# Transformer block: causal attention, gated convolution, cross-attention and MLP

A Trainium2 kernel in Tile, and a series of changes to it. Each change is traced through the code, then its result is given.

Every matrix product is formed from high and low float32r parts: ScalarE rounds the high part, VectorE or GpSimd subtracts the low part, and, outside the attention products, `mm3` accumulates three products in PSUM. A first phase normalises and transposes the token blocks, builds the rotary tables and projects the first head pair; `tc.manual_schedule` keeps the listed engines in code order there. `weave` then interleaves the attention steps of one head pair with the projection steps of the next, and convolution, cross-attention, output projection and MLP follow. Tiles share slots by tag, for example 4 for `P`, 5 for `QK` and `V`, 3 for `qk` and one PSUM bank for `tp`. Tile derives the waits from the order in which the code reads and writes each tile.

## The inputs

The reference program's inputs, by name, type and shape:

~~~text
x: float32 [1, 1024, 1024]
mem: float32 [1, 256, 1024]
positions: int32 [1, 1024]
g_pre_mix: float32 [1, 1024]
g_mem: float32 [1, 1024]
w_in: float32 [1, 1024, 2560]
w_mem_kv: float32 [1, 1024, 512]
conv_w: float32 [1, 3, 256]
g_attn_out: float32 [1, 512]
g_conv_out: float32 [1, 256]
g_xattn_out: float32 [1, 256]
w_out: float32 [1, 1024, 1024]
g_post_mix: float32 [1, 1024]
g_pre_mlp: float32 [1, 1024]
w_up: float32 [1, 1024, 4096]
w_down: float32 [1, 4096, 1024]
g_post_mlp: float32 [1, 1024]
~~~

## The kernel

This version passes the check below. Parts that the changes do not touch are left out, as marked.

~~~python
import math
from contextlib import ExitStack
import numpy as np
import concourse.bass as bass
import concourse.tile as tile
from concourse import mybir
from concourse._compat import with_exitstack
F = mybir.dt.float32
R = mybir.dt.float32r
I = mybir.dt.int32
AF = mybir.ActivationFunctionType
OP = mybir.AluOpType
PE, ACT, DVE, POOL = (getattr(mybir.EngineType, n) for n in ("PE", "Activation", "DVE", "Pool"))
AX = mybir.AxisListType
PSUM = bass.MemoryType.PSUM
DRAM = bass.MemoryType.DRAM
S = 1024
D = 1024
NS = S // 128
KT = D // 128
FF = 4 * D
NM = 256
EPS = 1e-6
BIG = 1e30
TWO_PI = float(np.float32(2.0 * math.pi))
def turns_chunks():
    from fractions import Fraction
    pi = Fraction(31415926535897932384626433832795028841971693993751, 10 ** 49)
    rest = 1 / (2 * pi)
    out = []
    for n in range(5):
        unit = Fraction(1, 2 ** (14 + 12 * n))
        q = rest // unit
        out.append(float(q * unit))
        rest -= q * unit
    return out
@with_exitstack
def hybrid_block(ctx, tc, x, mem, positions, g_pre_mix, g_mem, w_in, w_mem_kv, conv_w, g_attn_out,
                 g_conv_out, g_xattn_out, w_out, g_post_mix, g_pre_mlp, w_up, w_down, g_post_mlp,
                 ident_in, bias_in, invf_in, out):
    nc = tc.nc
    x, mem, w_in, w_mem_kv, conv_w = x[0], mem[0], w_in[0], w_mem_kv[0], conv_w[0]
    w_out, w_up, w_down, out = w_out[0], w_up[0], w_down[0], out[0]
    def pool(name, bufs=1, space=None, side="left"):
        kw = {"space": space} if space is not None else {"side": side, "reuse_waits": "tile"}
        return tc.tile_pool(name=name, bufs=bufs, **kw)
    consts = ctx.enter_context(pool("consts"))
    small = ctx.enter_context(pool("small", 3))
    stg = ctx.enter_context(pool("stage", 5))
    dram = ctx.enter_context(pool("scratch", 1, DRAM))
    ps = ctx.enter_context(pool("psum", 1, PSUM))
    y_d = dram.tile([S, D], F, name="y_d")
    x1_d = dram.tile([S, D], F, name="x1_d")
    def stage(cols=1024, name="stage"):
        return stg.tile([128, cols], F, name=name, tag="stage")
    def bank(tag, bufs, cols=512):
        return ps.tile([128, cols], F, name=tag, tag=tag, bufs=bufs)
    def mm_bank(cols=512):
        return bank("mm", 2, cols)
    def pt_bank():
        return bank("pt", 2)
    def s_bank():
        return bank("sc", 2)
    def ot_bank():
        return bank("ot", 1)
    def tp_bank():
        return bank("tp", 1)
    def copy(o, i, scale=1.0):
        nc.scalar.activation(o, i, AF.Copy, scale=scale)
    def lo_part(lo, src, hi, scale=None):
        if scale is None:
            nc.vector.tensor_sub(lo, src, hi.bitcast(F))
        else:
            nc.vector.scalar_tensor_tensor(lo, src, scale, hi.bitcast(F), op0=OP.mult, op1=OP.subtract)
    def split(hi, lo, src):
        copy(hi, src)
        lo_part(lo, src, hi)
    def mm3(o, a_hi, a_lo, b_hi, b_lo, first, last):
        nc.tensor.matmul(o, a_hi, b_hi, start=first, stop=False)
        nc.tensor.matmul(o, a_hi, b_lo, start=False, stop=False)
        nc.tensor.matmul(o, a_lo, b_hi, start=False, stop=last)
    ident = consts.tile([128, 128], F, name="ident")
    half_neg = consts.tile([128, 1], F, name="half_neg")
    nc.vector.memset(half_neg, -0.5)
    def bcast_load(dst, src_row, n):
        nc.sync.dma_start(dst, bass.AP(tensor=src_row.tensor, offset=src_row.offset, ap=[[0, 128], [1, n]]))
    def gain(src):
        g = gpool.tile([128, 1024], F, name="gain", tag="gain")
        bcast_load(g, src[0], 1024)
        return g
    def rstd(ss, width):
        n = ss.shape[1]
        ms = small.tile([128, n], F, name="ms", tag="ms")
        widths = width if isinstance(width, (list, tuple)) else [width] * n
        i = 0
        while i < n:
            k = i
            while k < n and widths[k] == widths[i]:
                k += 1
            nc.vector.tensor_scalar(ms[:, i:k], ss[:, i:k], 1.0 / widths[i], EPS, op0=OP.mult, op1=OP.add)
            i = k
        r = small.tile([128, n], F, name="rstd", tag="rstd")
        nc.gpsimd.tensor_tensor(r, ms, half_neg.to_broadcast([128, n]), op=OP.pow)
        return r
    def sumsq(acc, src, cols):
        sq = junk.tile([128, 1024], mybir.dt.bfloat16, name="sq", tag="sq")
        nc.scalar.activation(sq[:, :cols], src, AF.Square, accum_out=acc)
    def norm_to(o, src, g, r):
        nc.vector.scalar_tensor_tensor(o, src, r, g, op0=OP.mult, op1=OP.mult)
    def transpose_split(src, hi, lo, col, quads=(0, 1), bank=None):
        for q in quads:
            t = (bank or pt_bank)()
            for i in range(4):
                k = 4 * q + i
                nc.tensor.transpose(t[:, i * 128:(i + 1) * 128], src[:, k * 128:(k + 1) * 128], ident)
            v = t.rearrange("p (k s) -> p k s", k=4)
            split(hi[:, 4 * q:4 * q + 4, col:col + 128], lo[:, 4 * q:4 * q + 4, col:col + 128], v)
    junk = ctx.enter_context(pool("junk", 1))
    hpool = ExitStack()
    ph = hpool.enter_context(pool("hT", 1, side="right"))
    pw = hpool.enter_context(pool("w", 1, side="right"))
    hh = ph.tile([128, KT, S], R, name="hh")
    hl = ph.tile([128, KT, S], R, name="hl")
# ... lines 124 to 129 left out
    U, L = slice(0, 64), slice(64, 128)
    NSETS, NP, NT = 5, 4, 3
    pos = ac.tile([128, NS], I, name="pos")
    invf = ac.tile([128, 32], F, name="invf")
    taps = consts.tile([128, 2, 3], F, name="taps")
    first = consts.tile([128, 1], F, name="first")
    nc.scalar.activation(first, half_neg, AF.Square)
    cos = ac.tile([128, NS, 32], F, name="cos")
    sin = ac.tile([128, NS, 32], F, name="sin")
    XT = {}
    tokens = [x[st * 128:(st + 1) * 128] for st in order] + [mem[t * 128:(t + 1) * 128] for t in range(2)]
    def load_x(n):
        XT[n] = stage(name="xt")
        nc.sync.dma_start(XT[n], tokens[n])
    def load_w(src, c0s, width, n_kt, get=None, later=None, engines=None):
        cols = width * len(c0s)
        engines = engines or [nc.gpsimd]
        res = []
        for k0 in range(0, KT, n_kt):
            if get and k0==0:
                load_gain(0, ac.tile([128, S], F, name="g_pre", tag="bias"), g_pre_mix)
            if get and k0 == KT // 2:
                load_x(1)
                nc.sync.dma_start(pos, positions[0].rearrange("(t p) -> p t", p=128))
                nc.sync.dma_start(invf, bass.AP(tensor=invf_in.tensor, offset=invf_in.offset,
                                                ap=[[0, 128], [1, 32]]))
            raw = get() if get else stage(name="wraw")
            rv = raw[:, :n_kt * cols].rearrange("p (k c) -> p k c", k=n_kt)
            for i, c0 in enumerate(c0s):
                nc.sync.dma_start(rv[:, :, i * width:(i + 1) * width],
                                  src[k0 * 128:(k0 + n_kt) * 128, c0:c0 + width].rearrange(
                                      "(k p) c -> p k c", p=128))
            for k in range(n_kt):
                wt = []
                res.append(wt)
                def cut(rv=rv, k=k, wt=wt, eng=engines[(k0 + k) % len(engines)]):
                    wt.append(pw.tile([128, 384], R, name="wh", tag="wh", bufs=8))
                    wt.append(pw.tile([128, 384], R, name="wl", tag="wl", bufs=8))
                    copy(wt[0][:, :cols], rv[:, k])
                    eng.tensor_sub(wt[1][:, :cols], rv[:, k], wt[0][:, :cols].bitcast(F))
                if later is None:
                    cut()
                else:
                    later.append(cut)
        return res
    def load_w_in(j, **kw):
        return load_w(w_in, [128 * j, 512 + 128 * j, 1024 + 128 * j], 128, 2, **kw)
    ROUND = 1.5 * 2.0 ** 23
    def tables():
        def part(pool_, name, tag, bufs):
            return pool_.tile([128, NS, 32], F, name=name, tag=tag, bufs=bufs)
        A, A2 = part(pp, "tabA", "YT", 2), part(pp, "tabA2", "YT", 2)
        T, Ff = part(pp, "tabT", "yo", 1), part(pp, "tabF", "tmp", 1)
        A1 = rp.tile([128, NS, 32], R, name="tabA1", tag="ra", bufs=1)
        Ii = rp.tile([128, NS, 32], I, name="tabI", tag="rb", bufs=1)
        pf = ac.tile([128, NS], F, name="posf")
# ... lines 186 to 189 left out
        yield v.tensor_copy(pf, pos)
        yield v.tensor_mul(A, pf[:, :, None].to_broadcast(full), invf[:, None, :].to_broadcast(full))
        yield v.tensor_copy(A1, A)
        yield v.tensor_sub(A2, A, a1)
        yield v.tensor_scalar(T, a1, c[4], None, op0=OP.mult)
        for a, k in ((A2, 3), (a1, 3), (A2, 2)):
            yield v.scalar_tensor_tensor(T, a, c[k], T, op0=OP.mult, op1=OP.add)
        for a, k in ((a1, 2), (A2, 1), (a1, 1), (A2, 0), (a1, 0)):
            yield v.tensor_scalar(Ii, a, c[k], None, op0=OP.mult)
            yield v.scalar_tensor_tensor(Ff, a, c[k], Ii, op0=OP.mult, op1=OP.subtract)
            yield v.tensor_add(T, T, Ff)
        def reduce():
            v = nc.vector
            for o, shift in ((sin, 0.0), (cos, 0.25)):
                if shift:
                    v.tensor_scalar(T, T, shift, None, op0=OP.add)
                v.tensor_scalar(Ff, T, ROUND, ROUND, op0=OP.add, op1=OP.subtract)
                v.tensor_sub(o, T, Ff)
                v.tensor_scalar(o, o, 0.5, -0.5, op0=OP.min, op1=OP.max)
        reduces.append(reduce)
    reduces = []
    mt_h, mt_l = [], []
    def x_sums(n):
        ss = small.tile([128, 1], F, name="ss", tag="ss")
        sumsq(ss, XT[n], 1024)
        RS[n] = rstd(ss, D)
    def x_norm(n):
        norm_to(XT[n], XT[n], g_tok[n // NS], RS[n])
    def x_turn(n, q):
        t = pt_bank()
        for i in range(4):
            k = 4 * q + i
            nc.tensor.transpose(t[:, i * 128:(i + 1) * 128], XT[n][:, k * 128:(k + 1) * 128], ident)
        v = t.rearrange("p (k s) -> p k s", k=4)
        if n < NS:
            cl = slice(order[n] * 128, (order[n] + 1) * 128)
            split(hh[:, 4 * q:4 * q + 4, cl], hl[:, 4 * q:4 * q + 4, cl], v)
        else:
            if n == NS:
                mt_h.append(pp.tile([128, 4, 256], R, name="mth", tag="P", bufs=NP))
                mt_l.append(pp.tile([128, 4, 256], R, name="mtl", tag="P", bufs=NP))
            cl = slice((n - NS) * 128, (n - NS + 1) * 128)
            split(mt_h[q][:, :, cl], mt_l[q][:, :, cl], v)
    RS = {}
    XT[0] = stage(name="xt")
    for q in range(2):
        nc.sync.dma_start(XT[0][:, q * 512:(q + 1) * 512], tokens[0][:, q * 512:(q + 1) * 512])
    nc.sync.dma_start(ident, ident_in)
    g_tok = {}
    def load_gain(n, dst, src):
        g_tok[n] = dst
        bcast_load(dst, src[0], 1024)
    cuts = []
    wj = load_w_in(0, get=lambda: pp.tile([128, 1024], F, name="P", tag="P", bufs=NP), later=cuts,
                   engines=[nc.vector, nc.gpsimd])
    QT, VT = {}, {}
    def rope(p, st, eng=None, where=None):
        eng = eng or nc.vector
        qk = p[:, :256].rearrange("p (a b) -> p a b", b=32)
        wa, wb = where or ((rp, "ra"), (rp, "rb"))
        A, B = (t.tile([128, 8, 32], F, name=tag, tag=tag, bufs=1) for t, tag in (wa, wb))
        eng.tensor_mul(A, qk, cos[:, st, None, :].to_broadcast([128, 8, 32]))
        eng.tensor_mul(B, qk, sin[:, st, None, :].to_broadcast([128, 8, 32]))
        q = rp.tile([128, 2, 128], F, name="qk", tag="qk", bufs=3)
        av = A.rearrange("p (a h) b -> p a h b", h=2)
# ... lines 255 to 259 left out
    def proj_steps(j, c, w):
        V, q, banks = [], {}, {}
        def mms(i, k0, k1):
            st = 2 * c + i
            if k0 == 0:
                banks[i] = mm_bank()
                if not V:
                    V.append(kv.tile([128, 2, 2, 128], R, name="V", tag="V", bufs=NSETS))
# ... lines 268 to 276 left out
        def turn():
            tp = tp_bank()
            for t in range(2):
                for i in range(2):
                    nc.tensor.transpose(tp[:, t * 256 + i * 128:t * 256 + (i + 1) * 128], q[i][:, t], ident)
            QT[j, c] = qk_parts(tp)
        steps = []
        cost = 2 * 3 * 160
        if c < 0:
            for k0 in range(0, KT, 2):
                for i in (1, 0):
                    steps.append((cost, lambda i=i, k0=k0: mms(i, k0, k0 + 2)))
        else:
            for i in (1, 0):
                for k0 in range(0, KT, 2):
                    steps.append((cost, lambda i=i, k0=k0: mms(i, k0, k0 + 2)))
        return steps, (4 * 107, turn)
    def run(steps):
        for _, f in steps:
            f()
    def with_cuts(steps, cuts):
        cut = [(0, lambda a=a: [f() for f in a]) for a in [cuts[k:k + 2] for k in range(0, KT, 2)]]
        res = cut[:1]
        for n, step in enumerate(steps):
            res += cut[n + 1:n + 2] + [step]
        return res
    def ahead(f, *args):
        with tc.high_priority(10):
            f(*args)
    def weave(main, fill):
        tm, tf = sum(c for c, _ in main), sum(c for c, _ in fill)
        dm = df = 0.0
        n = 0
        for c, f in main:
            while n < len(fill) and df * tm <= dm * tf:
                fill[n][1]()
                df += fill[n][0]
                n += 1
            f()
            dm += c
        run(fill[n:])
    def hi_lo(T, t):
        copy(T[U, 0], t[U])
        copy(T[L, 1], t[L])
        lo_part(T[L, 0], t[U], T[U, 0])
        lo_part(T[U, 1], t[L], T[L, 1])
    def qk_parts(t, copy=copy):
        T = kv.tile([128, 2, 2, 256], R, name="QK", tag="QK", bufs=NSETS)
        hi_lo(T, t.rearrange("p (n c) -> p n c", n=2))
        K = kv.tile([128, 2, 256], R, name="KS", tag="KS", bufs=NSETS)
        copy(K[U], T[L, :, 1].bitcast(F))
        copy(K[L], T[U, :, 1].bitcast(F))
        return T, K
    def scores(o, q, k, ks):
        nc.tensor.matmul(o, q, k, start=True, stop=False)
        nc.tensor.matmul(o, q, ks, start=False, stop=True)
    def pt_parts(t, n):
        th = pp.tile([128, 512], R, name="th", tag="th", bufs=NT)
        tl = pp.tile([128, 512], R, name="tl", tag="tl", bufs=NT)
        split(th[:, :n], tl[:, :n], t[:, :n])
        return th, tl
    def combine(YT, ot, h):
        a, b = (slice(0, 64), slice(64, 128)) if h == 0 else (slice(64, 128), slice(0, 64))
        tmp = pp.tile([128, 256], F, name="tmp", tag="tmp", bufs=1)
        copy(tmp[a], ot[b, h * 256:(h + 1) * 256])
        nc.vector.tensor_add(YT[a], ot[a, h * 256:(h + 1) * 256], tmp[a])
    def y_store(YT, den, c, e0):
        rd = small.tile([128, 4], F, name="rd", tag="rd")
        nc.vector.reciprocal(rd, den)
        tp = tp_bank()
        for i in range(2):
            nc.tensor.transpose(tp[:, i * 128:(i + 1) * 128], YT[:, i * 128:(i + 1) * 128], ident)
        yo = pp.tile([128, 256], F, name="yo", tag="yo", bufs=1)
        nc.vector.tensor_mul(yo.rearrange("p (a b) -> p a b", b=64),
                             tp[:, :256].rearrange("p (a b) -> p a b", b=64),
                             rd[:, :, None].to_broadcast([128, 4, 64]))
        nc.sync.dma_start(y_d[c * 256:(c + 1) * 256, e0:e0 + 128].rearrange("(i p) e -> p i e", p=128),
                          yo.rearrange("p (i e) -> p i e", i=2))
    def head_steps(j, c, h, shared):
        P = [None, None]
        def qk(i):
            qb = 2 * c + i
            nk = (qb + 1) * 128
            if "den" not in shared:
                shared["den"] = small.tile([128, 4], F, name="den", tag="den")
            den = shared["den"]
            p = pp.tile([128, 1024], F, name="P", tag="P", bufs=NP)
            off = (7 - qb) * 128
            q = QT[j, c][0][:, h, 0, i * 128:(i + 1) * 128]
            m = 3.0e38
            for b0 in range(0, nk, 512):
                s = s_bank()
                n = min(512, nk - b0)
                for k0 in range(0, n, 256):
                    T, K = QT[j, (b0 + k0) // 256]
                    w = min(256, n - k0)
                    scores(s[:, k0:k0 + w], q, T[:, h, 1, :w], K[:, h, :w])
                mi = m
                m = small.tile([128, 1], F, name="m", tag="m")
                nc.vector.tensor_tensor_reduce(out=p[:, b0:b0 + n], in0=s[:, :n], in1=bias[:, off + b0:off + b0 + n],
                                               op0=OP.add, op1=OP.min, scale=-0.125, scalar=mi, accum_out=m)
            nc.scalar.activation(p[:, :nk], p[:, :nk], AF.Exp, scale=-1.0, bias=m,
                                 accum_out=den[:, 2 * i + h:2 * i + h + 1])
            P[i] = p
        parts = {}
        def turn(kp):
            t = pt_bank()
            blocks = [(0, 0), (0, 1), (1, 0), (1, 1)] if kp < c else [(0, 0), (0, 1), (1, 1)]
            for n, (kb, i) in enumerate(blocks):
                col = (2 * kp + kb) * 128
                nc.tensor.transpose(t[:, n * 128:(n + 1) * 128], P[i][:, col:col + 128], ident)
            parts[kp] = pt_parts(t, 128 * len(blocks))
        def pv(kp):
            if kp == 0 and h == 0:
                shared["ot"] = ot_bank()
                shared["YT"] = pp.tile([128, 256], F, name="YT", tag="YT", bufs=2)
            o = shared["ot"][:, h * 256:(h + 1) * 256]
            V = VT[j, kp]
            for n, b in enumerate(parts[kp]):
                nc.tensor.matmul(o, V[:, 0, h], b[:, 0:256], start=(kp == 0 and n == 0), stop=False,
                                 skip_group_check=True)
            for n, b in enumerate(parts[kp]):
                if kp == c:
                    nc.tensor.matmul(o[:, 128:256], V[:, 1, h], b[:, 256:384], start=False, stop=(n == 1),
                                     skip_group_check=True)
                else:
                    nc.tensor.matmul(o, V[:, 1, h], b[:, 256:512], start=False, stop=False,
                                     skip_group_check=True)
            if kp == c:
                combine(shared["YT"], shared["ot"], h)
        A = [(220 * (c + 1), lambda i=i: ahead(qk, i)) for i in range(2)]
        B = []
        for kp in range(c + 1 + 2):
            if kp <= c:
                B.append((428 if kp < c else 321, lambda kp=kp: turn(kp)))
            if kp >= 2:
                B.append((428, lambda kp=kp: pv(kp - 2)))
        return A, B
    def spread(B, A):
        n = len(B)
        return B[:1] + A[:1] + B[1:(n + 1) // 2] + A[1:] + B[(n + 1) // 2:] if n > 1 else A + B
    RAW, W = {}, {}
    def raw_mms(n, k0):
        st = order[n]
        c, i = divmod(st, 2)
        if k0 == 0:
            W[n] = mm_bank()
            if i:
                VT[0, c] = kv.tile([128, 2, 2, 128], R, name="V", tag="V", bufs=NSETS)
                RAW[c] = pp.tile([128, 2, 256], F, name="qkraw", tag="th" if c % 2 else "tl", bufs=NT)
        p = W[n]
        for k in range(k0, k0 + 2):
            a, b = hh[:, k, st * 128:(st + 1) * 128], hl[:, k, st * 128:(st + 1) * 128]
            mm3(p[:, :384], a, b, wj[k][0], wj[k][1], k == 0, k == KT - 1)
        if k0 + 2 == KT:
            copy(RAW[c][:, i], p[:, :256])
            v = p[:, 256:384].rearrange("p (h e) -> p h e", h=2)
            split(VT[0, c][:, i, :, 0:64], VT[0, c][:, i, :, 64:128], v)
    RQ = {}
    def rope0(n):
        c, i = divmod(order[n], 2)
        if i:
            RQ[c, i] = rope(RAW[c][:, i], order[n])
        else:
            RQ[c, i] = rope(RAW[c][:, i], order[n], nc.gpsimd, ((pp, "yo"), (pp, "tmp")))
    def turn0(c):
        tp = s_bank()
        for t in range(2):
            for i in range(2):
                nc.tensor.transpose(tp[:, t * 256 + i * 128:t * 256 + (i + 1) * 128], RQ[c, i][:, t], ident)
        QT[0, c] = qk_parts(tp, nc.vector.tensor_copy)
    def table_steps(n):
        for _ in range(n):
            next(tab, None)
    with tc.manual_schedule(engines={ACT, DVE, POOL, PE}):
        ss = small.tile([128, 2], F, name="ss2", tag="ss2")
        for q in range(2):
            sumsq(ss[:, q:q + 1], XT[0][:, q * 512:(q + 1) * 512], 512)
        s1 = small.tile([128, 1], F, name="s1", tag="s1")
        nc.vector.tensor_add(s1, ss[:, 0:1], ss[:, 1:2])
        r = rstd(s1, D)
        tab = tables()
        for q in range(2):
            cl = slice(q * 512, (q + 1) * 512)
            norm_to(XT[0][:, cl], XT[0][:, cl], g_tok[0][:, cl], r)
        cuts.pop(0)()
        x_turn(0, 0)
        cuts.pop(0)()
        x_turn(0, 1)
        x_sums(1)
        cuts.pop(0)()
        cuts.pop(0)()
        x_norm(1)
        raw_mms(0, 0)
        cuts.pop(0)()
        cuts.pop(0)()
        raw_mms(0, 2)
        cuts.pop(0)()
        cuts.pop(0)()
        table_steps(2)
        x_turn(1, 0)
# ... lines 478 to 481 left out
        load_x(4)
        x_sums(2)
        table_steps(2)
        x_norm(2)
        raw_mms(0, 6)
        x_sums(3)
        for n in range(1, NS):
            if n + 4 < NS + 2:
                load_x(n + 4)
            if n == 4:
                load_gain(1, kv.tile([128, S], F, name="g_mem", tag="QK", bufs=NSETS), g_mem)
            if n == 6:
                cuts = []
                wm = load_w(w_mem_kv, [0], 256, 4, later=cuts, engines=[nc.gpsimd, nc.gpsimd, nc.gpsimd, nc.vector])
            raw_mms(n, 0)
            x_turn(n + 1, 0)
            table_steps(2)
            if n == 5:
                for o in (sin, cos):
                    nc.scalar.activation(o, o, AF.Sin, scale=TWO_PI)
            raw_mms(n, 2)
            x_turn(n + 1, 1)
            if n + 2 < NS + 2:
                x_norm(n + 2)
            if n == 4:
                reduces[0]()
            table_steps(2)
            raw_mms(n, 4)
            if n + 3 < NS + 2:
                x_sums(n + 3)
            table_steps(2)
            for m in {5: (0, 1), 6: (2, 3), 7: (4, 5)}.get(n, ()):
                rope0(m)
            raw_mms(n, 6)
            if n >= 6:
                turn0(9 - n)
        for f in cuts[:2]:
            f()
        bias = ac.tile([128, S], F, name="bias", tag="bias")
        nc.sync.dma_start(bias, bias_in)
        x_turn(NS + 1, 0)
        for f in cuts[2:4]:
            f()
        x_turn(NS + 1, 1)
        rope0(6)
        rope0(7)
        for f in cuts[4:]:
            f()
        turn0(1)
        cuts = []
        wv = load_w(w_mem_kv, [256], 256, 4, later=cuts)
        turn0(0)
    with tc.manual_schedule(engines={ACT, DVE, POOL}):
        KM, VM = [], []
        b = [mm_bank() for _ in range(2)]
        for k in range(KT):
            for pr in range(2):
                c0 = pr * 128
                mm3(b[pr][:, :256], wm[k][0][:, c0:c0 + 128], wm[k][1][:, c0:c0 + 128], mt_h[k // 4][:, k % 4],
                    mt_l[k // 4][:, k % 4], k == 0, k == KT - 1)
            cuts[k]()
        bv = [pt_bank() for _ in range(2)]
        for k in range(KT):
# ... lines 545 to 548 left out
        for pr in range(2):
            T = kv.tile([128, 2, 1, 256], R, name="KM", tag="KM", bufs=2)
            hi_lo(T, b[pr][:, None, :256])
            K = kv.tile([128, 2, 256], R, name="KMS", tag="KMS", bufs=2)
            copy(K[U], T[L, :, 0].bitcast(F))
            copy(K[L], T[U, :, 0].bitcast(F))
            KM.append((T, K))
        for t in range(2):
            vm = kv.tile([128, 4, 128], R, name="VM", tag="VM", bufs=2)
# ... lines 558 to 560 left out
    def pair_windows(j):
# ... lines 562 to 566 left out
        for n, (c, h) in enumerate(tasks):
            nxt = ab[n + 1][0] if n + 1 < len(tasks) else []
            st = spread(ab[n][1], nxt)
            if late:
                st = st[:2] + [late.pop()] + st[2:]
            out[c] += st
            if h == 1:
                late.append((214, lambda c=c: y_store(shared[c]["YT"], shared[c]["den"], c, j * 128)))
        return out
    for j in range(3):
        cuts = []
        wj = load_w_in(j + 1, later=cuts)
        win = pair_windows(j)
        turns = []
        for c in (3, 2, 1, 0):
            steps, turn = proj_steps(j + 1, c, wj)
            if c == 3:
                steps = with_cuts(steps, cuts)
            weave(win[c], steps[:5] + turns + steps[5:])
            turns = [turn]
        run(turns)
    def proj_t(w, c0, half):
        b = mm_bank()
        for k in range(KT):
            mm3(b, w[k][0][:, c0:c0 + 128], w[k][1][:, c0:c0 + 128], hh[:, k, half * 512:(half + 1) * 512],
                hl[:, k, half * 512:(half + 1) * 512], k == 0, k == KT - 1)
        return b
    def proj_t_steps(w, c0, half, done):
        bank_ = []
        def f(k0):
            if k0 == 0:
                bank_.append(mm_bank())
            b = bank_[0]
            for k in range(k0, k0 + 2):
                mm3(b, w[k][0][:, c0:c0 + 128], w[k][1][:, c0:c0 + 128], hh[:, k, half * 512:(half + 1) * 512],
                    hl[:, k, half * 512:(half + 1) * 512], k == 0, k == KT - 1)
            if k0 + 2 == KT:
                done(b)
        return [(6 * 216, lambda k0=k0: f(k0)) for k0 in range(0, KT, 2)]
    QX = {}
    def qx_done(pr, half):
        def f(b):
            T = kv.tile([128, 2, 2, 256], R, name="QK", tag="QK", bufs=NSETS)
            hi_lo(T, b.rearrange("p (n c) -> p n c", n=2))
            for i in range(2):
                QX[2 * half + i, pr] = T[:, :, i]
        return f
    def xattn_steps(c):
        P = [None, None]
        den = {}
        def qk(i):
            if not den:
                for pr in range(2):
                    den[pr] = small.tile([128, 4], F, name=f"den{pr}", tag="den")
            p = pp.tile([128, 1024], F, name="P", tag="P", bufs=NP)
            for pr in range(2):
                s = s_bank()
                T, K = KM[pr]
                for h in range(2):
                    scores(s[:, h * 256:(h + 1) * 256], QX[c, pr][:, h, i * 128:(i + 1) * 128], T[:, h, 0], K[:, h])
                m = small.tile([128, 2], F, name="m2", tag="m2")
                nc.vector.tensor_reduce(m, s.rearrange("p (h k) -> p h k", h=2), axis=AX.X, op=OP.max)
                nc.vector.tensor_scalar(m, m, -0.125, None, op0=OP.mult)
                for h in range(2):
                    cl = slice((2 * pr + h) * 256, (2 * pr + h + 1) * 256)
                    nc.scalar.activation(p[:, cl], s[:, h * 256:(h + 1) * 256], AF.Exp, scale=0.125,
                                         bias=m[:, h:h + 1], accum_out=den[pr][:, 2 * i + h:2 * i + h + 1])
            P[i] = p
        parts, ot, YT = {}, {}, {}
        def turn(hd):
            t = pt_bank()
            for kb in range(2):
                for i in range(2):
                    n = 2 * kb + i
                    nc.tensor.transpose(t[:, n * 128:(n + 1) * 128],
                                        P[i][:, hd * 256 + kb * 128:hd * 256 + (kb + 1) * 128], ident)
            parts[hd] = pt_parts(t, 512)
        def pv(hd):
            pr, h = divmod(hd, 2)
            if h == 0:
                ot[pr] = ot_bank()
                YT[pr] = pp.tile([128, 256], F, name="YT", tag="YT", bufs=2)
            o = ot[pr][:, h * 256:(h + 1) * 256]
            for kb in range(2):
                for n, b in enumerate(parts[hd]):
                    nc.tensor.matmul(o, VM[kb][:, hd], b[:, kb * 256:(kb + 1) * 256],
                                     start=(kb == 0 and n == 0), stop=(kb == 1 and n == 1))
            combine(YT[pr], ot[pr], h)
        A = [(856, lambda i=i: qk(i)) for i in range(2)]
        B = [(428, lambda: turn(0))]
        for hd in range(4):
            if hd < 3:
                B.append((428, lambda hd=hd: turn(hd + 1)))
            B.append((428, lambda hd=hd: pv(hd)))
            if hd == 2:
                B.append((214, lambda: y_store(YT[0], den[0], c, 768)))
        return A, B, (214, lambda: y_store(YT[1], den[1], c, 896))
    for i in range(2):
        nc.sync.dma_start(taps[:, i], conv_w[:, i * 128:(i + 1) * 128].rearrange("t p -> p t"))
    def conv_parts(i):
        z, yc = {}, {}
        def c_done(half):
            def f(b):
                if not z:
                    z[0] = stage(name="z")
                copy(z[0][:, half * 512:(half + 1) * 512], b)
            return f
        def start():
            if not yc:
                yc[0] = stage(name="yc")
        def u_done(half):
            def f(b):
                start()
                y, zz = yc[0], z[0]
                s0, s1 = half * 512, (half + 1) * 512
                nc.vector.tensor_mul(zz[:, s0:s1], b, zz[:, s0:s1])
                nc.vector.tensor_scalar(y[:, s0:s1], zz[:, s0:s1], taps[:, i, 2:3], None, op0=OP.mult)
                for d in (1, 2):
                    a = max(s0, d)
                    nc.vector.scalar_tensor_tensor(y[:, a:s1], zz[:, a - d:s1 - d], taps[:, i, 2 - d:3 - d],
                                                   y[:, a:s1], op0=OP.mult, op1=OP.add)
            return f
        def b_done(half):
            def f(b):
                cl = slice(half * 512, (half + 1) * 512)
                nc.vector.tensor_mul(yc[0][:, cl], b, yc[0][:, cl])
            return f
        def turn(half):
            b = tp_bank()
            for n in range(4):
                nc.tensor.transpose(b[:, n * 128:(n + 1) * 128],
                                    yc[0][:, half * 512 + n * 128:half * 512 + (n + 1) * 128], ident)
            o = stage(512, name="yco")
            copy(o, b)
            nc.sync.dma_start(
                y_d[half * 512:(half + 1) * 512, 512 + i * 128:512 + (i + 1) * 128].rearrange(
                    "(t p) e -> p t e", p=128), o.rearrange("p (t e) -> p t e", t=4))
        return {"start": start, "c": c_done, "u": u_done, "b": b_done, "turn": lambda half: (428, lambda: turn(half))}
    B0, C0, U0, X0 = 1536, 1792, 2048, 2304
    cv = [conv_parts(i) for i in range(2)]
    def both(w, c0, done):
        return proj_t_steps(w, c0, 0, done(0)) + proj_t_steps(w, c0, 1, done(1))
    w = load_w(w_in, [X0, X0 + 128, C0], 128, 2)
    win = pair_windows(3)
    qx = {(pr, half): proj_t_steps(w, pr * 128, half, qx_done(pr, half)) for pr in range(2) for half in range(2)}
# ... lines 712 to 718 left out
    for n in range(4):
        nxt = xa[n + 1][0] if n < 3 else []
        B = spread(xa[n][1], nxt if n != 1 else [])
        if late:
            B = B[:2] + [late.pop()] + B[2:]
        xw.append(carry + B)
        carry = nxt if n == 1 else []
        late.append(xa[n][2])
    weave(xw[0] + xw[1], qx[0, 0] + qx[1, 0])
    w = load_w(w_in, [U0, B0, C0 + 128], 128, 2)
    u0s = both(w, 0, cv[0]["u"])
    weave(xw[2] + xw[3] + late, u0s)
# ... lines 731 to 734 left out
    run(bt + c1s[:1] + [cv[0]["turn"](0)] + c1s[1:2] + [cv[0]["turn"](1)] + c1s[2:])
    w = load_w(w_in, [U0 + 128, B0 + 128], 128, 4)
    g_y = gpool.tile([128, 1024], F, name="gy", tag="gain")
    bcast_load(g_y[:, 0:512], g_attn_out[0], 512)
    bcast_load(g_y[:, 512:768], g_conv_out[0], 256)
    bcast_load(g_y[:, 768:1024], g_xattn_out[0], 256)
    YS, YP, OB, XR = {}, {}, {}, {}
    def xr_load(st):
        XR[st] = stage(name="xr")
        nc.sync.dma_start(XR[st], x[st * 128:(st + 1) * 128])
    def y_norm(st, groups=((0, 512), (512, 256), (768, 256)), get=None):
        if st not in YS:
            YS[st] = get() if get else stage(name="y")
        y, n = YS[st], len(groups)
        for e0, wd in groups:
# ... lines 750 to 753 left out
        ss = small.tile([128, n], F, name="ssy", tag=f"ssy{n}")
        for n, (e0, wd) in enumerate(groups):
            sumsq(ss[:, n:n + 1], y[:, e0:e0 + wd], wd)
        r = rstd(ss, [wd for _, wd in groups])
        for n, (e0, wd) in enumerate(groups):
            norm_to(y[:, e0:e0 + wd], y[:, e0:e0 + wd], g_y[:, e0:e0 + wd], r[:, n:n + 1])
# ... lines 760 to 763 left out
    oh = po.tile([128, KT, D], R, name="oh")
    ol = po.tile([128, KT, D], R, name="ol")
    lows = []
    def wo_load(k):
        raw = stage(name="woraw")
        nc.sync.dma_start(raw, w_out[k * 128:(k + 1) * 128])
        copy(oh[:, k], raw)
        lows.append(lambda: lo_part(ol[:, k], raw, oh[:, k]))
    def wo_low():
        if lows:
            lows.pop(0)()
            if WO:
                wo_load(WO.pop(0))
    WO = list(range(KT))
# ... lines 778 to 781 left out
    g_pm = gx.tile([128, 1024], F, name="g_pm")
    bcast_load(g_pm, g_pre_mlp[0], 1024)
    g_po = gx.tile([128, 1024], F, name="g_po")
    bcast_load(g_po, g_post_mix[0], 1024)
    def y_turn(st, k0, k1):
        if k0 == 0:
            YP[st] = (yt.tile([128, KT, 128], R, name="yh", tag="yh"), yt.tile([128, KT, 128], R, name="yl", tag="yl"))
        y, (yh, yl) = YS[st], YP[st]
        t = pt_bank()
        for k in range(k0, k1):
            nc.tensor.transpose(t[:, (k - k0) * 128:(k - k0 + 1) * 128], y[:, k * 128:(k + 1) * 128], ident)
        split(yh[:, k0:k1], yl[:, k0:k1], t[:, :(k1 - k0) * 128].rearrange("p (k s) -> p k s", s=128))
    YO = {}
    def y_mm(st, part):
        if part == 0:
            YO[st] = [f() for f in ([pt_bank] if st == NS - 1 else [s_bank, mm_bank][st % 2:][:1]) * 2]
        yh, yl = YP[st]
        h, ks = ((0, (0, 1)), (0, (2, 3)), (1, (0, 1)), (1, (2, 3)), (0, (6, 7)), (1, (6, 7)), (0, (4, 5)),
                 (1, (4, 5)))[part]
        for k in ks:
            mm3(YO[st][h], yh[:, k], yl[:, k], oh[:, k, h * 512:(h + 1) * 512], ol[:, k, h * 512:(h + 1) * 512],
                k == 0, k == 5)
# ... lines 804 to 823 left out
    h2h = p2.tile([128, KT, S], R, name="h2h")
    h2l = p2.tile([128, KT, S], R, name="h2l")
    pwu = mpool.enter_context(pool("wu", 2, side="right"))
    bpool2 = ExitStack()
    def y_post(st):
        o = YO[st]
        ss = small.tile([128, 2], F, name="ss2", tag="ss2")
# ... lines 831 to 834 left out
        s1 = small.tile([128, 1], F, name="s1", tag="s1")
# ... lines 836 to 842 left out
        s2 = small.tile([128, 1], F, name="s1b", tag="s1b")
# ... lines 844 to 847 left out
    def h2_turn(st, q):
        transpose_split(OB[st], h2h, h2l, st * 128, (q,), (ot_bank, tp_bank)[q])
    WU = {}
    def up_w(ff, get=None):
        raw = get() if get else stage(name="wuraw")
        rv = raw.rearrange("p (k c) -> p k c", k=KT)
        nc.sync.dma_start(rv, w_up[:, ff * 128:(ff + 1) * 128].rearrange("(k p) c -> p k c", p=128))
        uh = pwu.tile([128, KT, 128], R, name="uh", tag="uh")
        ul = pwu.tile([128, KT, 128], R, name="ul", tag="ul")
        split(uh, ul, rv)
        WU[ff] = uh, ul
    yb = bpool2.enter_context(pool("yb", 2, side="right"))
    def y_tile():
        return yb.tile([128, 1024], F, name="yb", tag="yb")
# ... lines 862 to 889 left out
    acc = pa.tile([128, NS, D], F, name="acc")
    pf = mpool.enter_context(pool("f", 1))
    pd = mpool.enter_context(pool("wd", 1))
    TCH = 4
    NCH = FF // 128 // TCH
    for c in range(NCH):
        f = [None] * (2 * TCH)
        def up(t, half):
# ... lines 898 to 904 left out
            fr = pf.tile([128, 512], F, name="fr", tag="fr", bufs=2)
            nc.scalar.activation(fr, b, AF.Relu)
            nc.vector.scalar_tensor_tensor(fr, b, 0.0, fr, op0=OP.max, op1=OP.mult)
            fh = pf.tile([128, 512], R, name="fh", tag="fh", bufs=2 * TCH)
            fl = pf.tile([128, 512], R, name="fl", tag="fl", bufs=2 * TCH)
# ... lines 910 to 915 left out
        for t in range(TCH):
# ... lines 917 to 919 left out
            dh = pd.tile([128, 1024], R, name="dh", tag="dh", bufs=TCH)
            dl = pd.tile([128, 1024], R, name="dl", tag="dl", bufs=TCH)
            split(dh, dl, raw)
            wd.append((dh, dl))
        def down(st, cl, bank_of=None):
            half, off = divmod(st, 4)
            b = (bank_of or pt_bank)()[:, :cl.stop - cl.start]
            for t in range(TCH):
                fh, fl = f[2 * t + half]
                mm3(b, fh[:, off * 128:(off + 1) * 128], fl[:, off * 128:(off + 1) * 128], wd[t][0][:, cl],
                    wd[t][1][:, cl], t == 0, t == TCH - 1)
            return b
# ... lines 932 to 941 left out
        with tc.manual_schedule(engines={DVE}):
            XL, SS, R1 = {}, {}, {}
            def piece(st, c0, c1, i):
                cl = slice(c0, c1)
                b = down(st, cl, (pt_bank, mm_bank, s_bank)[(2 * st + i) % 3])
                nc.vector.tensor_add(acc[:, st, cl], b, acc[:, st, cl])
                sumsq(SS[st][:, i:i + 1], acc[:, st, cl], c1 - c0)
            def norm(st):
                s1 = small.tile([128, 1], F, name="s1", tag="s1")
                nc.vector.tensor_reduce(s1, SS[st], axis=AX.X, op=OP.add)
                R1[st] = rstd(s1, D)
            def gains(st, h, eng=nc.vector):
                cl = slice(h * 512, (h + 1) * 512)
                eng.tensor_mul(acc[:, st, cl], acc[:, st, cl], g_po2[:, cl])
            def store(st, h):
                cl = slice(h * 512, (h + 1) * 512)
                xr = XL[st]
                nc.vector.scalar_tensor_tensor(xr[:, cl], acc[:, st, cl], R1[st], xr[:, cl], op0=OP.mult, op1=OP.add)
                nc.sync.dma_start(out[st * 128:(st + 1) * 128, cl], xr[:, cl])
            end = NS - 1
            for st in range(NS):
                n = 2 if st < end else 3
                SS[st] = small.tile([128, n], F, name="ssl", tag="ss2" if n == 2 else "ssy3")
# ... lines 965 to 986 left out
_INS = ["x", "mem", "positions", "g_pre_mix", "g_mem", "w_in", "w_mem_kv", "conv_w", "g_attn_out", "g_conv_out",
        "g_xattn_out", "w_out", "g_post_mix", "g_pre_mlp", "w_up", "w_down", "g_post_mlp"]
def constants():
    ident = np.eye(128, dtype=np.float32)
    p = np.arange(128)[:, None]
    delta = p - np.arange(S)[None, :] + 7 * 128
    c = ((delta >= 0) & (delta <= 128)).astype(np.int64)
    c += (delta >= 0) & (delta <= 512) & (delta % 4 == 0)
    c += (delta >= 0) & (delta % 16 == 0)
    bias = np.where(c > 0, 8.0 * np.log(np.maximum(c, 1).astype(np.float64)), -BIG).astype(np.float32)
    e = np.arange(32, dtype=np.float32) * np.float32(2.0) / np.float32(64)
    invf = np.power(np.float32(10000.0), -e).astype(np.float32)
    return {"ident": ident, "bias": bias, "invf": invf}
def kernel(**inputs):
# ... lines 1001 to 1005 left out
    args = [nc.dram_tensor(f"in_{n}", a.shape, mybir.dt.from_np(a.dtype), kind="ExternalInput").ap()
            for n, a in arrays.items()]
    o = nc.dram_tensor("out_0", (1, S, D), F, kind="ExternalOutput").ap()
# ... lines 1009 to 1013 left out
~~~

## The check

Each version is built for the chip and then run in the instruction-level simulator with its race detector on. The run must end, and the outputs must be finite and agree with the reference within bounds. A version can fail by a data race (a PSUM bank conflict among them), a semaphore race, a deadlock, NaN or inf, wrong values, a read of memory that it has not written, or a refusal by the build. The simulator fills memory that was never written with NaN and refuses most reads of bytes that still belong to an earlier tile. Tile gives a tile its slot at its first write; tiles of one tag take their slots in the order in which the code first writes them, while other ready work may be reordered; a deadlock over slots is found when the kernel is built.

## Change 1, to the kernel above

~~~diff
--- before.py
+++ after.py
@@ -37,7 +37,7 @@
 @with_exitstack
 def hybrid_block(ctx, tc, x, mem, positions, g_pre_mix, g_mem, w_in, w_mem_kv, conv_w, g_attn_out,
                  g_conv_out, g_xattn_out, w_out, g_post_mix, g_pre_mlp, w_up, w_down, g_post_mlp,
-                 ident_in, bias_in, invf_in, out):
+                 ident_in, bias_in, invf_in, out, dbg=None):
     nc = tc.nc
     x, mem, w_in, w_mem_kv, conv_w = x[0], mem[0], w_in[0], w_mem_kv[0], conv_w[0]
     w_out, w_up, w_down, out = w_out[0], w_up[0], w_down[0], out[0]
@@ -300,9 +300,6 @@
         for n, step in enumerate(steps):
             res += cut[n + 1:n + 2] + [step]
         return res
-    def ahead(f, *args):
-        with tc.high_priority(10):
-            f(*args)
     def weave(main, fill):
         tm, tf = sum(c for c, _ in main), sum(c for c, _ in fill)
         dm = df = 0.0
@@ -404,7 +401,7 @@
                                      skip_group_check=True)
             if kp == c:
                 combine(shared["YT"], shared["ot"], h)
-        A = [(220 * (c + 1), lambda i=i: ahead(qk, i)) for i in range(2)]
+        A = [(220 * (c + 1), lambda i=i: qk(i)) for i in range(2)]
         B = []
         for kp in range(c + 1 + 2):
             if kp <= c:
@@ -492,7 +489,7 @@
                 load_gain(1, kv.tile([128, S], F, name="g_mem", tag="QK", bufs=NSETS), g_mem)
             if n == 6:
                 cuts = []
-                wm = load_w(w_mem_kv, [0], 256, 4, later=cuts, engines=[nc.gpsimd, nc.gpsimd, nc.gpsimd, nc.vector])
+                wm = load_w(w_mem_kv, [0], 256, 4, later=cuts, engines=[nc.gpsimd, nc.vector])
             raw_mms(n, 0)
             x_turn(n + 1, 0)
             table_steps(2)
~~~

The change drops the `ahead` wrapper, so `qk` is issued at ordinary priority, alternates the `wm` low-part subtractions between `nc.gpsimd` and `nc.vector`, and adds an unused `dbg` argument. Two things are to be checked: whether every `P`, `sc` and `den` slot can be freed without `qk` being promoted, and whether the `wl` subtractions now on DVE wait only on work that its manual order lets finish.

`spread` sets the next head's two `qk` steps inside the current head's `B`, so 2 + 2 `P` tiles meet `NP` = 4 slots. The fifth `P` is written after every `turn` of the first head, the last reader of its `P[i]`. Each of the two `sc` banks is read by the `tensor_tensor_reduce` directly behind its `scores`. A chunk's `den` is released by its `y_store`, popped into the next task's steps, so two are live in three slots. Each release precedes in code the write that needs it, and priority only ranks ready work.

With two engines, `engines[(k0 + k) % len(engines)]` puts cuts 1, 3, 5 and 7 on DVE. Each needs its `wraw` load, its `wh` from ACT, and a `wl` slot that `raw_mms(7, ...)` released. The longest new chain starts at cut 5: its `wl` follows cut 4's on Pool, behind `rope0(7)`, whose `qk` slot needs `turn0(1)`. PE gets there through `x_turn(NS + 1, 1)`; both take banks and inputs from work traced before cut 4, so the chain ends.

Verdict: it passes the check.

Result: the version passed the check.

## Change 2, to the kernel above

~~~diff
--- before.py
+++ after.py
@@ -510,7 +510,7 @@
             if n + 3 < NS + 2:
                 x_sums(n + 3)
             table_steps(2)
-            for m in {5: (0, 1), 6: (2, 3), 7: (4, 5)}.get(n, ()):
+            for m in {5: (0, 1), 6: (2, 3), 7: (4, 5, 6, 7)}.get(n, ()):
                 rope0(m)
             raw_mms(n, 6)
             if n >= 6:
~~~

The change adds `rope0(6)` and `rope0(7)` to the calls made at `n == 7`, ahead of `raw_mms(7, 6)`, and keeps the later calls. Two things are to be checked: whether the part of `RAW[c]` that each `rope0` call reads has been written by then, and whether the three `qk` slots are freed by `turn0` in an order the manual schedule can follow with two more tiles.

`raw_mms(n, k0)` writes its part of `RAW[c]` in one line, `copy(RAW[c][:, i], p[:, :256])`, under `if k0 + 2 == KT`. `KT` is 8, so only the call with `k0` = 6 writes. `rope0(n)` uses the same `divmod(order[n], 2)` and reads those 256 columns in `eng.tensor_mul(A, qk, ...)`. The half for `rope0(6)` was written by `raw_mms(6, 6)`, one pass earlier. The half for `rope0(7)` is written by `raw_mms(7, 6)`, the line below the call. Tile makes a read wait for writes traced before it. None covers this half, and the `copy` itself must wait for the read, so unwritten bytes are read.

The `qk` slots close no circle: `rope0(5)` and the early `rope0(6)` need `turn0(2)`, which on PE stands behind `raw_mms(7, 6)`, and that needs neither; the kept `rope0(7)` needs `turn0(1)`, which PE reaches through `x_turn(NS + 1, 1)`.

The kept later calls replace `RQ[c, i]` before `turn0(0)`, so no instruction uses the early results. A chip would rotate stale bytes into unread tiles without harm; the simulator's rule on unwritten memory is what breaks.

Verdict: it reads memory that it has not written, or goes out of bounds.

Result: the version read memory that it had not written, or went out of bounds.

~~~text
RuntimeError: Attempt to read data for sbuf tensor qkraw_589 (id: 108) accessed memory that's uninitialized
~~~

## Change 3, to the kernel above

This one passes the check and is taken as given; a later change starts from it.

~~~diff
--- before.py
+++ after.py
@@ -209,9 +209,14 @@
         reduces.append(reduce)
     reduces = []
     mt_h, mt_l = [], []
-    def x_sums(n):
+    def x_sums(n, vector=False):
         ss = small.tile([128, 1], F, name="ss", tag="ss")
-        sumsq(ss, XT[n], 1024)
+        if vector:
+            sq = junk.tile([128, 1024], mybir.dt.bfloat16, name="sq", tag="sq")
+            nc.vector.tensor_tensor_reduce(out=sq, in0=XT[n], in1=XT[n], op0=OP.mult, op1=OP.add, scale=1.0,
+                                           scalar=0.0, accum_out=ss)
+        else:
+            sumsq(ss, XT[n], 1024)
         RS[n] = rstd(ss, D)
     def x_norm(n):
         norm_to(XT[n], XT[n], g_tok[n // NS], RS[n])
~~~

## Change 4, on top of change 1

This one passes the check and is taken as given; a later change starts from it.

~~~diff
--- before.py
+++ after.py
@@ -209,9 +209,14 @@
         reduces.append(reduce)
     reduces = []
     mt_h, mt_l = [], []
-    def x_sums(n):
+    def x_sums(n, vector=False):
         ss = small.tile([128, 1], F, name="ss", tag="ss")
-        sumsq(ss, XT[n], 1024)
+        if vector:
+            sq = junk.tile([128, 1024], mybir.dt.bfloat16, name="sq", tag="sq")
+            nc.vector.tensor_tensor_reduce(out=sq, in0=XT[n], in1=XT[n], op0=OP.mult, op1=OP.add, scale=1.0,
+                                           scalar=0.0, accum_out=ss)
+        else:
+            sumsq(ss, XT[n], 1024)
         RS[n] = rstd(ss, D)
     def x_norm(n):
         norm_to(XT[n], XT[n], g_tok[n // NS], RS[n])
~~~

## Change 5, on top of change 4

~~~diff
--- before.py
+++ after.py
@@ -314,7 +314,8 @@
                 fill[n][1]()
                 df += fill[n][0]
                 n += 1
-            f()
+            with tc.high_priority(10):
+                f()
             dm += c
         run(fill[n:])
     def hi_lo(T, t):
~~~

The change makes `weave` issue each of its main steps under `tc.high_priority(10)`, leaving the fill steps at ordinary priority. Two things are to be checked: whether tiles of tags that main and fill steps share, such as `tp`, can get their slots in code order with main steps promoted, and whether promoted readers of `QT`, `VT` and `QX` still follow the fill steps that write them.

`tp` has one bank, taken by fill steps in `turn` and by main steps in `y_store`, and its tiles are first written in code order. A promoted `y_store` behind a `turn` waits for the `hi_lo` in that turn's `qk_parts`, which needs a `QK` slot. With `NSETS` = 5, `QT[j + 1, 2]` takes the slot of `QT[j, 3]`, last read by `qk` steps two weaves earlier. Priority ranks only ready work, so the `turn` finishes. One main-only wait points forward: the next chunk's cross-attention `den` needs a slot that `y_store` frees later, but `nc.vector.reciprocal(rd, den)` needs a finished `den` and one of three `rd` slots, which earlier `y_store` calls free.

`f()` is called where it stood, so the tracing order is unchanged. In pass `j` main steps read entries `j` of `QT` and `VT` while fill steps write entries `j + 1`; `run(fill[n:])` and `run(turns)` complete those before the next pass. `qx_done` enters `QX[0, pr]` and `QX[1, pr]` in one weave, and `carry` holds the `qk` steps of `xa[2]` for the following one. Each promoted read thus has its writer traced first and is not ready until that write is done.

Verdict: it passes the check.

Result: the version passed the check.

## Change 6, on top of change 3

~~~diff
--- before.py
+++ after.py
@@ -497,7 +497,7 @@
                 load_gain(1, kv.tile([128, S], F, name="g_mem", tag="QK", bufs=NSETS), g_mem)
             if n == 6:
                 cuts = []
-                wm = load_w(w_mem_kv, [0], 256, 4, later=cuts, engines=[nc.gpsimd, nc.gpsimd, nc.gpsimd, nc.vector])
+                wm = load_w(w_mem_kv, [0], 256, 4, later=cuts, engines=[nc.gpsimd, nc.vector])
             raw_mms(n, 0)
             x_turn(n + 1, 0)
             table_steps(2)
@@ -515,7 +515,7 @@
             if n + 3 < NS + 2:
                 x_sums(n + 3)
             table_steps(2)
-            for m in {5: (0, 1), 6: (2, 3), 7: (4, 5)}.get(n, ()):
+            for m in {5: (0, 1), 6: (2, 3), 7: (4, 5, 6, 7)}.get(n, ()):
                 rope0(m)
             raw_mms(n, 6)
             if n >= 6:
@@ -528,8 +528,6 @@
         for f in cuts[2:4]:
             f()
         x_turn(NS + 1, 1)
-        rope0(6)
-        rope0(7)
         for f in cuts[4:]:
             f()
         turn0(1)
~~~

The change moves `rope0(6)` and `rope0(7)` from after the loop to the `n == 7` pass, before `raw_mms(7, 6)`, and alternates the `wm` subtractions between `nc.gpsimd` and `nc.vector`. Two things are to be checked: whether `RAW[c][:, i]` is written before each `rope0` reads it, and whether the three `qk` slots come free through `turn0` under the manual engine orders.

`rope0(7)` reads `RAW[c][:, i]` for `c, i = divmod(order[7], 2)`, through the 256 columns that `eng.tensor_mul(A, qk, ...)` takes. The writer of that half is `copy(RAW[c][:, i], p[:, :256])`, guarded by `if k0 + 2 == KT`, so with `KT` = 8 it is traced in `raw_mms(7, 6)`, directly below the new calls. `rope0(6)` is covered by `raw_mms(6, 6)` of the pass before. For `rope0(7)` no earlier write exists to wait on, and the later `copy` is held behind the read. It reads a half that was never written.

The `qk` slots do come free. The tiles of `rope0(5)` and `rope0(6)` need `turn0(2)`, and that of `rope0(7)` needs `turn0(1)`. PE reaches both through `raw_mms(7, 6)` and the two `x_turn(NS + 1, ...)` calls, whose inputs are traced before the ropes; no `wm` subtraction, on Pool or DVE, stands in that path.

No later call rotates block `order[7]` again, so `turn0(0)` would carry the stale values into `QT[0, 0]` on a chip as well.

Verdict: it reads memory that it has not written, or goes out of bounds.

Result: the version read memory that it had not written, or went out of bounds.

~~~text
RuntimeError: Attempt to read data for sbuf tensor qkraw_589 (id: 108) accessed memory that's uninitialized
~~~
